# A change to a kernel

A Trainium2 kernel in Tile. Each change is traced through the code before it is run; then its result is given, and at the end why.

## The reference

~~~python
import math
import jax
import jax.numpy as jnp
from jax import lax
import numpy as np
D_MODEL = 1024
BATCH = 1
SEQ = 256
DEPTH = 4
CHUNK = 64
N_MIXERS = 3
N_A = (DEPTH + 2) // 3
N_B = (DEPTH + 1) // 3
N_C = DEPTH // 3
D_FF = 2816
EPS = 1e-6
NEG_INF = -1e30
HEADS_A = 16
HEAD_DIM_A = D_MODEL // HEADS_A
LEFT_CHUNKS = 8
BAND = (LEFT_CHUNKS + 1) * CHUNK
REL_CLIP = 128
GMLP_CHUNK = 128
D_GATE = D_MODEL
GMLP_GROUPS = 8
GMLP_GROUP_DIM = D_GATE // GMLP_GROUPS
HEADS_C = 8
HEAD_DIM_C = D_MODEL // (2 * HEADS_C)
Q_BLOCK = 128
kernel_name = 'hybrid_streaming_interleaved_block'
def rms_norm(x, g):
    xf = x.astype(jnp.float32)
    y = xf * lax.rsqrt(jnp.mean(xf * xf, axis=-1, keepdims=True) + EPS)
    return (y * g.astype(jnp.float32)).astype(x.dtype)
def swiglu(h, w_in, w_out):
    gate, up = jnp.split(h @ w_in, 2, axis=-1)
    return (jax.nn.silu(gate) * up) @ w_out
def mixer_a(h, w_qkv, rel_bias, w_o):
    B, S, D = h.shape
    nc = S // CHUNK
    pad = LEFT_CHUNKS * CHUNK
    q, k, v = jnp.split(h @ w_qkv, 3, axis=-1)
    q = q.reshape(B, nc, CHUNK, HEADS_A, HEAD_DIM_A).transpose(1, 0, 2, 3, 4)
    k = jnp.pad(k.reshape(B, S, HEADS_A, HEAD_DIM_A), ((0, 0), (pad, 0), (0, 0), (0, 0)))
    v = jnp.pad(v.reshape(B, S, HEADS_A, HEAD_DIM_A), ((0, 0), (pad, 0), (0, 0), (0, 0)))
    rel = jnp.clip(pad + jnp.arange(CHUNK)[:, None] - jnp.arange(BAND)[None, :], -REL_CLIP, REL_CLIP) + REL_CLIP
    bias = rel_bias.astype(jnp.float32)[:, rel]
    scale = HEAD_DIM_A ** -0.5
    def one_chunk(args):
        c, qc = args
        start = c * CHUNK
        kb = lax.dynamic_slice_in_dim(k, start, BAND, axis=1)
        vb = lax.dynamic_slice_in_dim(v, start, BAND, axis=1)
        s = jnp.einsum('bqhd,bkhd->bhqk', qc, kb).astype(jnp.float32) * scale + bias
        valid = (start - pad + jnp.arange(BAND)) >= 0
        s = jnp.where(valid, s, NEG_INF)
        p = jax.nn.softmax(s, axis=-1).astype(vb.dtype)
        return jnp.einsum('bhqk,bkhd->bqhd', p, vb)
    o = lax.map(one_chunk, (jnp.arange(nc), q))
    o = o.transpose(1, 0, 2, 3, 4).reshape(B, S, D)
    return o @ w_o
def mixer_b(h, w_in, ln_g, ln_b, w_s, b_s, w_o):
    B, S, _ = h.shape
    n = S // GMLP_CHUNK
    u, v = jnp.split(jax.nn.gelu(h @ w_in, approximate=False), 2, axis=-1)
    vf = v.astype(jnp.float32)
    mu = jnp.mean(vf, axis=-1, keepdims=True)
    var = jnp.mean(jnp.square(vf - mu), axis=-1, keepdims=True)
    v = ((vf - mu) * lax.rsqrt(var + EPS) * ln_g.astype(jnp.float32) + ln_b.astype(jnp.float32)).astype(h.dtype)
    v = v.reshape(B, n, GMLP_CHUNK, GMLP_GROUPS, GMLP_GROUP_DIM)
    causal = jnp.tril(jnp.ones((GMLP_CHUNK, GMLP_CHUNK), dtype=bool))
    w = jnp.where(causal[None], w_s, 0.0)
    sv = jnp.einsum('gts,bnsgc->bntgc', w, v) + b_s.T[None, None, :, :, None]
    y = u * sv.reshape(B, S, D_GATE)
    return y @ w_o
def mixer_c(h, w_qkv, lam, subln_g, w_o, lambda_init):
    B, S, D = h.shape
    nb = S // Q_BLOCK
    q, k, v = jnp.split(h @ w_qkv, 3, axis=-1)
    q = q.reshape(B, nb, Q_BLOCK, HEADS_C, 2, HEAD_DIM_C).transpose(1, 0, 2, 3, 4, 5)
    k = k.reshape(B, S, HEADS_C, 2, HEAD_DIM_C)
    v = v.reshape(B, S, HEADS_C, 2 * HEAD_DIM_C)
    lamf = lam.astype(jnp.float32)
    lam_full = jnp.exp(jnp.sum(lamf[0] * lamf[1])) - jnp.exp(jnp.sum(lamf[2] * lamf[3])) + lambda_init
    slopes = 2.0 ** (-8.0 * (jnp.arange(HEADS_C, dtype=jnp.float32) + 1.0) / HEADS_C)
    kpos = jnp.arange(S)
    scale = HEAD_DIM_C ** -0.5
    def one_block(args):
        blk, qblk = args
        qpos = blk * Q_BLOCK + jnp.arange(Q_BLOCK)
        dist = jnp.abs(qpos[:, None] - kpos[None, :]).astype(jnp.float32)
        alibi = -slopes[:, None, None] * dist
        allowed = kpos[None, :] < (qpos[:, None] // CHUNK + 1) * CHUNK
        s = jnp.einsum('bqhmd,bkhmd->bmhqk', qblk, k).astype(jnp.float32) * scale + alibi
        s = jnp.where(allowed, s, NEG_INF)
        p = jax.nn.softmax(s, axis=-1)
        a = p[:, 0] - lam_full * p[:, 1]
        return jnp.einsum('bhqk,bkhe->bqhe', a.astype(v.dtype), v)
    o = lax.map(one_block, (jnp.arange(nb), q))
    o = o.transpose(1, 0, 2, 3, 4).reshape(B, S, HEADS_C, 2 * HEAD_DIM_C)
    o = rms_norm(o, subln_g) * (1.0 - lambda_init)
    return o.reshape(B, S, D) @ w_o
def setup_inputs(seed: int = 0) -> dict:
    key = jax.random.key(seed)
    ks = jax.random.split(key, 20)
    def nrm(k, shape, scale):
        return jax.random.normal(k, shape, jnp.float32) * scale
    D = D_MODEL
    return {
        'x': nrm(ks[0], (BATCH, SEQ, D), 1.0),
        'norm_g': 1.0 + nrm(ks[1], (DEPTH, 6, D), 0.05),
        'ff1_w_in': nrm(ks[2], (DEPTH, D, 2 * D_FF), D ** -0.5),
        'ff1_w_out': nrm(ks[3], (DEPTH, D_FF, D), D_FF ** -0.5),
        'ff2_w_in': nrm(ks[4], (DEPTH, D, 2 * D_FF), D ** -0.5),
        'ff2_w_out': nrm(ks[5], (DEPTH, D_FF, D), D_FF ** -0.5),
        'a_w_qkv': nrm(ks[6], (N_A, D, 3 * D), D ** -0.5),
        'a_rel_bias': nrm(ks[7], (N_A, HEADS_A, 2 * REL_CLIP + 1), 0.5),
        'a_w_o': nrm(ks[8], (N_A, D, D), D ** -0.5),
        'b_w_in': nrm(ks[9], (N_B, D, 2 * D_GATE), D ** -0.5),
        'b_ln_g': 1.0 + nrm(ks[10], (N_B, D_GATE), 0.05),
        'b_ln_b': nrm(ks[11], (N_B, D_GATE), 0.05),
        'b_w_s': nrm(ks[12], (N_B, GMLP_GROUPS, GMLP_CHUNK, GMLP_CHUNK), GMLP_CHUNK ** -0.5),
        'b_b_s': 1.0 + nrm(ks[13], (N_B, GMLP_GROUPS, GMLP_CHUNK), 0.1),
        'b_w_o': nrm(ks[14], (N_B, D_GATE, D), D_GATE ** -0.5),
        'c_w_qkv': nrm(ks[15], (N_C, D, 3 * D), D ** -0.5),
        'c_lambda': nrm(ks[16], (N_C, 4, HEAD_DIM_C), 0.1),
        'c_subln_g': 1.0 + nrm(ks[17], (N_C, 2 * HEAD_DIM_C), 0.05),
        'c_w_o': nrm(ks[18], (N_C, D, D), D ** -0.5),
    }
def reference(x, norm_g, ff1_w_in, ff1_w_out, ff2_w_in, ff2_w_out, a_w_qkv, a_rel_bias, a_w_o, b_w_in, b_ln_g, b_ln_b, b_w_s, b_b_s, b_w_o, c_w_qkv, c_lambda, c_subln_g, c_w_o):
    for i in range(DEPTH):
        g = norm_g[i]
        x = x + 0.5 * rms_norm(swiglu(rms_norm(x, g[0]), ff1_w_in[i], ff1_w_out[i]), g[1])
        h = rms_norm(x, g[2])
        kind, j = i % N_MIXERS, i // N_MIXERS
        if kind == 0:
            m = mixer_a(h, a_w_qkv[j], a_rel_bias[j], a_w_o[j])
        elif kind == 1:
            m = mixer_b(h, b_w_in[j], b_ln_g[j], b_ln_b[j], b_w_s[j], b_b_s[j], b_w_o[j])
        else:
            lambda_init = 0.8 - 0.6 * math.exp(-0.3 * i)
            m = mixer_c(h, c_w_qkv[j], c_lambda[j], c_subln_g[j], c_w_o[j], lambda_init)
        x = x + rms_norm(m, g[3])
        x = x + 0.5 * rms_norm(swiglu(rms_norm(x, g[4]), ff2_w_in[i], ff2_w_out[i]), g[5])
    return x
_drawn_inputs = setup_inputs
def setup_inputs(seed=0):
    import zlib
    import numpy as np
    out = dict(_drawn_inputs(seed))
    spreads = {}
    factors = {'b_ln_g': 3.789, 'b_ln_b': 3.65}
    for name, (base, spread) in spreads.items():
        noise = np.random.default_rng([zlib.crc32(name.encode()), seed]).standard_normal(out[name].shape)
        drawn = base * np.exp(spread * noise) if base else spread * noise
        out[name] = jnp.asarray(drawn.astype(out[name].dtype))
    for name, factor in factors.items():
        out[name] = (out[name] * factor).astype(out[name].dtype)
    return out
~~~

## The kernel

This version passes the check below.

~~~python
import math
from contextlib import ExitStack
import concourse.bass as bass
import concourse.tile as tile
from concourse import mybir
from concourse._compat import with_exitstack
from concourse.masks import make_identity
F32 = mybir.dt.float32
BF16 = mybir.dt.bfloat16
F32R = mybir.dt.float32r
AF = mybir.ActivationFunctionType
ALU = mybir.AluOpType
AX = mybir.AxisListType
P = 128
D = 1024
S = 256
DEPTH = 4
KD = D // P
DFF = 2816
NJ = DFF // P
EPS = 1e-6
CHUNK = 64
HA = 16
HC = 8
LAMBDA_LAYER = 2
LAMBDA_INIT = 0.8 - 0.6 * math.exp(-0.3 * LAMBDA_LAYER)
WC = 2048
PIECE = 1024
SLOTS = 8
MASKED = -1e30
FAR = 1e32
@with_exitstack
def encoder_trunk_kernel(
    ctx: ExitStack,
    tc: tile.TileContext,
    x_t: bass.AP,
    gains: bass.AP,
    w: bass.AP,
    a_bias: bass.AP,
    b_ln_g: bass.AP,
    b_ln_b: bass.AP,
    b_ws: bass.AP,
    b_bs: bass.AP,
    c_lambda: bass.AP,
    c_subln: bass.AP,
    out: bass.AP,
):
    nc = tc.nc
    const = ctx.enter_context(tc.tile_pool(name="const", bufs=1))
    wpool = ctx.enter_context(tc.tile_pool(name="wpool", bufs=3))
    act = ctx.enter_context(tc.tile_pool(name="act", bufs=1))
    tmp = ctx.enter_context(tc.tile_pool(name="tmp", bufs=2))
    small = ctx.enter_context(tc.tile_pool(name="small", bufs=2))
    pp = ctx.enter_context(tc.tile_pool(name="pp", bufs=3, space=bass.MemoryType.PSUM))
    pst = ctx.enter_context(tc.tile_pool(name="pst", bufs=2, space=bass.MemoryType.PSUM))
    ctx.enter_context(
        tc.manual_schedule(engines={mybir.EngineType.PE, mybir.EngineType.DVE, mybir.EngineType.Activation})
    )
    class Stream:
        def __init__(self):
            self.pieces = {}
            self.raws = []
            self.now = 0
            self.split_next = 0
            self.allowed = SLOTS
            self.held = True
            self.pending = None
        def load(self):
            c = len(self.raws)
            raw = wpool.tile([P, WC], F32, tag="raw", name="w_raw")
            self.raws.append(raw)
            if c > 0:
                nc.sync.dma_start(raw, w[c])
        def split(self):
            i = self.split_next
            self.split_next += 1
            while len(self.raws) <= i // 2:
                self.load()
            raw = self.raws[i // 2][:, (i % 2) * PIECE:(i % 2 + 1) * PIECE]
            hi = wpool.tile([P, PIECE], F32R, tag="hi", name="w_hi", bufs=SLOTS)
            lo = wpool.tile([P, PIECE], F32R, tag="lo", name="w_lo", bufs=SLOTS)
            if i == 0:
                for a in range(0, PIECE, PIECE // 2):
                    self.high(raw, hi, slice(a, a + PIECE // 2))
                    self.low(raw, hi, lo, slice(a, a + PIECE // 2))
            else:
                self.high(raw, hi, slice(0, PIECE))
                self.settle()
                self.pending = (raw, hi, lo, slice(0, PIECE))
            if i % 2 == 1:
                self.raws[i // 2] = None
            self.pieces[i] = (hi, lo)
        def high(self, raw, hi, cols):
            nc.scalar.copy(hi[:, cols], raw[:, cols])
        def low(self, raw, hi, lo, cols):
            nc.vector.tensor_tensor(lo[:, cols], raw[:, cols], hi[:, cols].bitcast(F32), op=ALU.subtract)
        def settle(self):
            if self.pending:
                self.low(*self.pending)
                self.pending = None
        def pump(self, most=None):
            while not self.held and self.split_next < min(self.allowed, 2 * w.shape[0]) and most != 0:
                self.split()
                most = most and most - 1
        def peek(self, ahead=0):
            if self.now + ahead == self.split_next - 1:
                self.settle()
            return self.pieces[self.now + ahead]
        def done(self, n=1, most=None):
            for _ in range(n):
                del self.pieces[self.now]
                self.now += 1
                self.allowed += 1
            self.pump(most)
        def hold(self):
            self.held = True
        def resume(self):
            self.held = False
            self.pump()
    W = Stream()
    def mm3(o, ah, al, bh, bl, start, stop, skip=False):
        nc.tensor.matmul(o, ah, bh, start=start, stop=False, skip_group_check=skip)
        nc.tensor.matmul(o, al, bh, start=False, stop=False, skip_group_check=skip)
        nc.tensor.matmul(o, ah, bl, start=False, stop=stop, skip_group_check=skip)
    def pair():
        return pp.tile([P, 2, 512], F32, tag="pp", name="pp_t")
    def bank():
        return pst.tile([P, 512], F32, tag="pst", name="pst_t")
    xr = act.tile([P, KD, S], F32, tag="xr", name="xr")
    g_sb = const.tile([P, DEPTH, 6, KD], F32, name="g_sb")
    nc.scalar.dma_start(g_sb, gains)
    W.load()
    def load_x(a, b):
        nc.sync.dma_start(xr[:, a:b, :], x_t[:, a:b, :])
    def load_first(a, b):
        nc.sync.dma_start(W.raws[0][:, a:b], w[0][:, a:b])
    load_x(0, 2)
    load_first(0, PIECE // 2)
    load_first(PIECE // 2, PIECE)
    load_x(2, 5)
    load_x(5, KD)
    load_first(PIECE, WC)
    W.load()
    nc.scalar.preload_act_table(AF.Sqrt)
    ident = const.tile([P, P], F32, name="ident")
    make_identity(nc, ident)
    ones = const.tile([P, 2], F32, name="ones")
    nc.vector.memset(ones, 1.0)
    eps_t = const.tile([P, 1], F32, name="eps_t")
    nc.vector.memset(eps_t, EPS)
    filler = const.tile([P, S], BF16, name="filler")
    nc.vector.memset(filler, 1.0)
    for i in (1, 5):
        nc.vector.tensor_scalar_mul(g_sb[:, :, i, :], g_sb[:, :, i, :], 0.5)
    class Warm:
        def __init__(self):
            self.ps = pair()
        def __call__(self, n):
            for _ in range(n):
                nc.tensor.matmul(self.ps[:, 0, 0:S], filler[:, 0:P], filler, start=True, stop=True)
    def column_sums(ps, sq, first, last):
        for h in range(2):
            nc.tensor.matmul(
                ps[:, h:h + 1], sq[:, h * P:(h + 1) * P], ones[:, 0:1],
                start=(first and h == 0), stop=(last and h == 1), skip_group_check=True,
            )
    def inv_sqrt(srcs, n, scale):
        sd = small.tile([P, n], F32, tag=f"sd{n}", name="sd")
        for cols, src, bias in srcs:
            nc.scalar.activation(sd[:, cols], src, AF.Sqrt, bias=bias, scale=scale)
        r = small.tile([P, n], F32, tag=f"rs{n}", name="rs")
        nc.vector.reciprocal(r, sd)
        return r
    def spread(col, ps):
        nc.tensor.matmul(ps, col.broadcast_to([P, P]), ident, start=True, stop=True)
    def spread2(r):
        ps = bank()
        for h in range(2):
            spread(r[:, h:h + 1], ps[:, h * P:(h + 1) * P])
        return ps[:, 0:S]
    class Normed:
        def __init__(self, update, gain):
            self.h = act.tile([P, KD, S], F32R, tag="xh", name="xh")
            self.l = act.tile([P, KD, S], F32R, tag="xl", name="xl")
            acc = tmp.tile([P, 2, S], F32, tag="sqacc", name="sqacc", bufs=1)
            self.acc = acc
            groups = ((0, 1), (1, 2), (2, 4), (4, 6), (6, 8))
            update.multiply(*groups[0])
            for g, (a, b) in enumerate(groups):
                update.add(a, b)
                for k in range(a, b):
                    nc.scalar.activation(self.h[:, k, :], xr[:, k, :], AF.Copy, scale=gain[:, k:k + 1])
                if g > 1:
                    self.square(a - 2)
                if g > 0:
                    self.low(gain, *groups[g - 1])
                if g + 1 < len(groups):
                    update.multiply(*groups[g + 1])
            self.square(KD - 2)
            self.low(gain, *groups[-1])
            nc.vector.tensor_tensor(self.acc, self.acc, self.sq, op=ALU.add)
            nc.vector.tensor_tensor(self.acc[:, 0, :], self.acc[:, 0, :], self.acc[:, 1, :], op=ALU.add)
            W.resume()
        def square(self, a):
            if a == 0:
                nc.scalar.activation(self.acc, xr[:, 0:2, :], AF.Square)
                return
            if a > 2:
                nc.vector.tensor_tensor(self.acc, self.acc, self.sq, op=ALU.add)
            self.sq = tmp.tile([P, 2, S], F32, tag="sq2", name="sq2")
            nc.scalar.activation(self.sq, xr[:, a:a + 2, :], AF.Square)
        def low(self, gain, a, b):
            for k in range(a, b):
                nc.vector.scalar_tensor_tensor(
                    self.l[:, k, :], xr[:, k, :], gain[:, k:k + 1], self.h[:, k, :].bitcast(F32),
                    op0=ALU.mult, op1=ALU.subtract,
                )
        def sums(self, func, keep):
            ps = bank()
            column_sums(ps, self.acc[:, 0, :], True, True)
            if keep:
                self.bias = small.tile([P, 2], F32, tag="epsv", name="epsv", bufs=2)
                nc.vector.tensor_scalar(self.bias, ps[:, 0:2], EPS / D, EPS * EPS, op0=ALU.mult, op1=ALU.add)
            self.tok = inv_sqrt([(slice(0, 2), ps[:, 0:2], eps_t)], 2, 1.0 / D)
            nc.scalar.preload_act_table(func)
        def spread(self):
            ps = spread2(self.tok)
            self.bc = tmp.tile([P, S], F32, tag="rbc", name="rbc", bufs=1)
            nc.scalar.copy(self.bc, ps)
    class Branch:
        def __init__(self, gain):
            self.gain = gain
        def tile_done(self, d, ps):
            if d == 0:
                self.yg = act.tile([P, KD, S], F32, tag="yg", name="yg")
                self.acc = tmp.tile([P, S], F32, tag="ysq", name="ysq", bufs=1)
            sq = tmp.tile([P, S], F32, tag="sq1", name="sq1") if d > 0 else self.acc
            nc.scalar.activation(sq, ps, AF.Square)
            nc.scalar.activation(self.yg[:, d, :], ps, AF.Copy, scale=self.gain[:, d:d + 1])
            if d == KD - 1:
                self.ss = bank()
                column_sums(self.ss, self.acc, True, False)
                self.warm = Warm()
                self.warm(1)
                column_sums(self.ss, sq, False, True)
            elif d > 0:
                nc.vector.tensor_tensor(self.acc, self.acc, sq, op=ALU.add)
        def finish(self, pre=None):
            if pre is None:
                srcs = [(slice(0, 2), self.ss[:, 0:2], eps_t)]
            else:
                srcs = [(slice(h, h + 1), self.ss[:, h:h + 1], pre[:, h:h + 1]) for h in range(2)]
            f = inv_sqrt(srcs, 2, 1.0 / D)
            self.warm(8)
            fb = spread2(f)
            self.warm(12)
            return Update(self.yg, fb)
    class Update:
        def __init__(self, yg, fb):
            self.yg, self.fb, self.t = yg, fb, {}
        def multiply(self, a, b):
            t = tmp.tile([P, 2, S], F32, tag="upd", name="upd")[:, 0:b - a, :]
            nc.vector.tensor_tensor(
                t, self.yg[:, a:b, :], self.fb.unsqueeze(1).broadcast_to([P, b - a, S]), op=ALU.mult
            )
            self.t[a] = t
        def add(self, a, b):
            nc.vector.tensor_tensor(xr[:, a:b, :], xr[:, a:b, :], self.t.pop(a), op=ALU.add)
    LARGE = {"h0": 4 * D, "h1": 2 * D, "l0": 2 * D, "l1": 4 * D}
    def large(tag, shape, dtype=F32):
        t = act.tile([P, LARGE[tag]], dtype, tag=tag, name=tag)
        n = math.prod(shape)
        return t[:, 0:n].rearrange("p (a b) -> p a b", a=shape[0]) if len(shape) > 1 else t[:, 0:n]
    def blocks(piece):
        return [part.rearrange("p (k c) -> p k c", k=KD) for part in piece]
    def project_pair(n, together, between=lambda piece: None, finish=lambda ps: None):
        ps = pair()
        if together:
            ws = [blocks(W.peek(i)) for i in range(4)]
            for k in range(KD):
                for xs in (n.h, n.l):
                    for i in range(4):
                        o = ps[:, i // 2, i % 2 * S:(i % 2 + 1) * S]
                        for part in ws[i] if xs is n.h else ws[i][:1]:
                            nc.tensor.matmul(
                                o, part[:, k, :], xs[:, k, :], start=(k == 0 and i % 2 == 0 and xs is n.h and part is ws[i][0]),
                                stop=(k == KD - 1 and xs is n.l), skip_group_check=True,
                            )
            W.done(4, 2)
        else:
            for i in range(4):
                wh, wl = blocks(W.peek())
                for k in range(KD):
                    mm3(
                        ps[:, i // 2, i % 2 * S:(i % 2 + 1) * S], wh[:, k, :], wl[:, k, :], n.h[:, k, :], n.l[:, k, :],
                        start=(k == 0), stop=(k == KD - 1),
                    )
                between(i)
                if i == 3:
                    finish(ps)
                W.done(1, 2)
        return ps
    def ffn(l, which, update):
        n = Normed(update, g_sb[:, l, 4 * which, :])
        hs = [large(tag, (n, S), F32R) for tag, n in (("h0", 16), ("h1", 6), ("l0", 8), ("l1", 14))]
        def hidden(k, n=1):
            h, l = (hs[0], k) if k < 16 else (hs[1], k - 16), (hs[2], k) if k < 8 else (hs[3], k - 8)
            return [t[:, a:a + n, :] for t, a in (h, l)]
        first = l == 0 and which == 0
        def gate(jp, ps):
            gs = tmp.tile([P, 2, S], F32, tag="gs", name="gs")
            nc.vector.tensor_tensor(gs, ps[:, :, 0:S], n.bc.unsqueeze(1).broadcast_to([P, 2, S]), op=ALU.mult)
            nc.scalar.activation(gs, gs, AF.Silu)
            hf = tmp.tile([P, 2, S], F32, tag="hf", name="hf", bufs=3)
            nc.vector.tensor_tensor(hf, ps[:, :, S:2 * S], gs, op=ALU.mult)
            hh, hl = hidden(2 * jp, 2)
            nc.scalar.copy(hh, hf)
            nc.vector.tensor_tensor(hl, hf, hh.bitcast(F32), op=ALU.subtract)
        held = [None]
        def between(jp):
            def at(i):
                if jp == 1 and i == 0:
                    n.sums(AF.Silu, keep=True)
                if jp == 1 and i == 1:
                    n.spread()
                    gate(0, held[0])
            return at
        for jp in range(NJ // 2):
            ps = project_pair(n, jp == 0 and not first, between(jp))
            if jp == 0:
                held[0] = ps
            else:
                gate(jp, ps)
        nc.scalar.preload_act_table(AF.Sqrt)
        br = Branch(g_sb[:, l, 4 * which + 1, :])
        b = 0
        for d in range(KD):
            o = pair()[:, 0, 0:S]
            for k in range(NJ):
                wh, wl = blocks(W.peek())
                hh, hl = hidden(k)
                mm3(o, wh[:, b, :], wl[:, b, :], hh[:, 0, :], hl[:, 0, :], start=(k == 0), stop=(k == NJ - 1))
                b += 1
                if b == KD:
                    if d == KD - 1 and k == NJ - 1:
                        W.hold()
                    W.done()
                    b = 0
            br.tile_done(d, o)
        return br.finish(n.bias)
    def project_out(parts, gain, between=lambda k: None):
        br = Branch(gain)
        ws = [blocks(W.peek(e)) for e in range(4)]
        os = [ps[:, e, 0:S] for ps in (pair(), pair()) for e in range(2)]
        for k in range(KD):
            between(k)
            oh, ol = parts(k)
            for (wh, wl), o in zip(ws, os):
                nc.tensor.matmul(o, wh[:, k, :], oh, start=(k == 0), stop=False, skip_group_check=True)
                nc.tensor.matmul(o, wl[:, k, :], oh, start=False, stop=False, skip_group_check=True)
            for (wh, wl), o in zip(ws, os):
                nc.tensor.matmul(o, wh[:, k, :], ol, start=False, stop=(k == KD - 1), skip_group_check=True)
            if k >= 4:
                W.pump(1)
        W.done(4, 2)
        for d in range(4):
            br.tile_done(d, os[d])
        for d in range(4, KD):
            o = pair()[:, 0, 0:S]
            wh, wl = blocks(W.peek())
            for k in range(KD):
                oh, ol = parts(k)
                mm3(o, wh[:, k, :], wl[:, k, :], oh, ol, start=(k == 0), stop=(k == KD - 1))
            if d == KD - 1:
                W.hold()
            br.tile_done(d, o)
            W.done(1, 2 if d < KD - 2 else 0)
        return br.finish()
    def joined(early, outs):
        def parts(k, n=None):
            return [x[:, k % 4] if n is None else x[:, k % 4:k % 4 + n] for x in (early if k < 4 else outs)]
        return parts
    class Wide:
        def __init__(self, n, done):
            self.n, self.done = n, done
        def block(self, piece, kk):
            wh, wl = [part.rearrange("p (k c) -> p k c", k=2)[:, kk % 2, :] for part in piece]
            for xs, ws, first in ((self.n.h, wh, True), (self.n.h, wl, False), (self.n.l, wh, False)):
                for t in range(2):
                    nc.tensor.matmul(
                        self.ps[:, t, :], xs[:, kk, t * P:(t + 1) * P], ws,
                        start=(kk == 0 and first), stop=(kk == KD - 1 and xs is self.n.l), skip_group_check=True,
                    )
        def run(self, between=lambda q: None, most=2):
            self.ps = pair()
            for q in range(4):
                for kk in (2 * q, 2 * q + 1):
                    self.block(W.peek(), kk)
                if q == 3:
                    self.done()
                between(q)
                W.done(1, most)
    BLOCKS = ((0, 0), (1, 1), (1, 0))
    def scale_qk(n, ps):
        qk = tmp.tile([P, 4, S], F32, tag="qk", name="qk")
        nc.vector.tensor_tensor(
            qk, ps.rearrange("p e (u t) -> p (e u) t", u=2), n.bc.unsqueeze(1).broadcast_to([P, 4, S]), op=ALU.mult
        )
        return qk
    def scores(q, k):
        sc = pair()
        for n, (qt, kt) in enumerate(BLOCKS):
            for m in range(2):
                rows = slice(m * 64, (m + 1) * 64)
                nc.tensor.matmul(
                    sc[:, m, n * P:(n + 1) * P], q[rows, qt * P:(qt + 1) * P], k[rows, kt * P:(kt + 1) * P],
                    start=True, stop=True,
                )
        return sc
    def soft_exp(s, scale):
        nm = small.tile([P, 2, 2], F32, tag="nm", name="nm")
        nc.vector.tensor_reduce(nm[:, :, 0], s[:, :, 0:P], axis=AX.X, op=ALU.max, negate=True)
        nc.vector.tensor_reduce(nm[:, :, 1], s[:, :, P:3 * P], axis=AX.X, op=ALU.max, negate=True)
        if scale != 1.0:
            nc.vector.tensor_scalar_mul(nm, nm, scale)
        sums = small.tile([P, 2, 2], F32, tag="sums", name="sums")
        e = tmp.tile([P, 2, 3 * P], F32, tag="hf", name="ex", bufs=3)
        for m in range(2):
            for qt, cols in ((0, slice(0, P)), (1, slice(P, 3 * P))):
                nc.scalar.activation(
                    e[:, m, cols], s[:, m, cols], AF.Exp, bias=nm[:, m, qt:qt + 1], scale=scale,
                    accum_out=sums[:, m, qt:qt + 1],
                )
        return e, sums
    def inverse(sums):
        r = small.tile([P, 2, 2], F32, tag="rsum", name="rsum")
        nc.vector.reciprocal(r, sums)
        return r
    def transpose_probs(p, dst):
        ps = bank()
        for blk, at in ((0, 0), (2, 1), (1, 2)):
            nc.tensor.transpose(ps[:, at * P:(at + 1) * P], p[:, blk * P:(blk + 1) * P], ident)
        nc.scalar.copy(dst, ps[:, 0:3 * P])
    def attention(n, softmax, transposes, v_done, mix, prepare=lambda: None):
        wide = Wide(n, lambda: None)
        wide.run()
        ps_v = wide.ps
        qk, sc, pending, probs = {}, [], {}, {}
        def early(j):
            if j == 0:
                n.sums(AF.Exp, keep=False)
                v_done(0, ps_v)
            if j == 1:
                n.spread()
            if j == 2:
                prepare()
        def finish(t):
            probs[t] = pending.pop(t)()
        def quarter(i, j):
            if j == 0:
                sc.extend(scores(qk[i][:, 2 * e, :], qk[i][:, 2 * e + 1, :]) for e in range(2))
            if j in (1, 2) and i > 0:
                transposes(2 * i - 3 + j, probs.pop(2 * i - 3 + j))
            if j in (0, 1):
                pending[2 * i + j] = softmax(2 * i + j, sc.pop(0))
            if j in (1, 3):
                finish(2 * i + j // 2)
        def scaled(i):
            def at(ps):
                qk[i] = scale_qk(n, ps)
            return at
        project_pair(n, False, early, scaled(0))
        last = KD // 2 - 1
        for i in range(last):
            project_pair(n, False, lambda j: quarter(i, j), scaled(i + 1))
        def late(j):
            quarter(last, j)
            mix(j)
        wide.done = lambda: v_done(1, wide.ps)
        wide.run(late, 0)
        def rest():
            for e in range(2):
                transposes(2 * last + e, probs.pop(2 * last + e))
        return rest
    def mixer_a(l, i, update):
        n = Normed(update, g_sb[:, l, 2, :])
        pt = []
        for tag, heads in (("h0", 10), ("h1", 4)):
            t = large(tag, (heads, 3 * P))
            pt += [t[:, h, :] for h in range(heads)]
        t = act.tile([P, 2, 3 * P], F32, tag="yg", name="pt")
        pt += [t[:, h, :] for h in range(2)]
        rest = large("l1", (4 * D,))
        v = rest[:, 2 * D:4 * D].rearrange("p (t c) -> p t c", t=2)
        bias = [large("l0", (2 * D,)), rest[:, 0:2 * D]]
        bias = [b.rearrange("p (h b k) -> p h b k", h=HA // 2, b=2) for b in bias]
        for a in range(0, HA, 4):
            b = bias[a // 8][:, a % 8:a % 8 + 4]
            nc.scalar.dma_start(b, a_bias[i, :, a:a + 4])
            nc.gpsimd.memset(b[0:CHUNK, :, 0, CHUNK:P], MASKED)
        def softmax(t, sc):
            s = tmp.tile([P, 2, 3 * P], F32, tag="gs", name="s")
            b = bias[t // 4][:, 2 * t % 8:2 * t % 8 + 2]
            nc.vector.scalar_tensor_tensor(
                s[:, :, 0:P], sc[:, :, 0:P], 0.125, b[:, :, 0, :], op0=ALU.mult, op1=ALU.add
            )
            nc.vector.scalar_tensor_tensor(
                s[:, :, P:3 * P], sc[:, :, P:3 * P], 0.125, b.rearrange("p h b k -> p h (b k)"),
                op0=ALU.mult, op1=ALU.add,
            )
            ex, sums = soft_exp(s, 1.0)
            def finish():
                r = inverse(sums)
                for m in range(2):
                    nc.vector.tensor_scalar_mul(ex[:, m, 0:P], ex[:, m, 0:P], r[:, m, 0:1])
                    nc.vector.tensor_scalar_mul(ex[:, m, P:3 * P], ex[:, m, P:3 * P], r[:, m, 1:2])
                return ex
            return finish
        def transposes(t, ex):
            for m in range(2):
                transpose_probs(ex[:, m, :], pt[2 * t + m])
        def v_done(c, ps):
            for t in range(2):
                nc.scalar.activation(v[:, t, c * 512:(c + 1) * 512], ps[:, t, :], AF.Copy, scale=n.tok[:, t:t + 1])
        early, outs = [], []
        def apply(tp):
            ps = pair()
            for e in range(2):
                for m in range(2):
                    h = 2 * (tp + e) + m
                    rows, cols = slice(m * 64, (m + 1) * 64), slice(h * 64, (h + 1) * 64)
                    nc.tensor.matmul(ps[rows, e, 0:S], v[:, 0, cols], pt[h][:, 0:S], start=True, stop=False)
                    nc.tensor.matmul(ps[rows, e, P:S], v[:, 1, cols], pt[h][:, S:3 * P], start=False, stop=True)
            return ps[:, :, 0:S]
        parts = joined(early, outs)
        def split(tp, src):
            oh, ol = parts(tp, 2)
            nc.scalar.copy(oh, src)
            nc.vector.tensor_tensor(ol, src, oh.bitcast(F32), op=ALU.subtract)
        def mix(j):
            if j == 0:
                t = large("l0", (KD, S), F32R)
                early.extend((t[:, 0:4], t[:, 4:8]))
            if j in (0, 2):
                split(j, apply(j))
        def between(k):
            if k == 0:
                outs.extend(
                    act.tile([P, 4, S], F32R, tag=tag, name=name) for tag, name in (("xh", "oh"), ("xl", "ol"))
                )
            if k == 1:
                late()
            if k == 2:
                split(4, apply(4))
            if k == 3:
                split(6, apply(6))
            if k == 6:
                nc.scalar.preload_act_table(AF.Sqrt)
        late = attention(n, softmax, transposes, v_done, mix)
        return project_out(parts, g_sb[:, l, 3, :], between)
    def mixer_b(l, i, update):
        n = Normed(update, g_sb[:, l, 2, :])
        v = large("l0", (2, D))
        mb = large("l1", (4, D))
        lng, lnb = mb[:, 0, :], mb[:, 1, :]
        bs, ws = [mb[:, a, :].rearrange("p (g t) -> p g t", g=KD) for a in (2, 3)]
        nc.scalar.dma_start(ws, b_ws[i])
        nc.scalar.dma_start(lng, b_ln_g[i].unsqueeze(0).broadcast_to([P, D]))
        nc.scalar.dma_start(lnb, b_ln_b[i].unsqueeze(0).broadcast_to([P, D]))
        nc.scalar.dma_start(mb[:, 2, :], b_bs[i].unsqueeze(0).broadcast_to([P, D]))
        nc.gpsimd.affine_select(
            ws, ws, pattern=[[0, KD], [1, P]], compare_op=ALU.is_ge, fill=0.0, base=0, channel_multiplier=-1
        )
        st = small.tile([P, 2, 2, 6], F32, tag="bnst", name="bnst", bufs=1)
        mv = small.tile([P, 2, 2], F32, tag="mv", name="mv", bufs=1)
        def v_done(c, ps):
            for t in range(2):
                nc.scalar.activation(v[:, t, c * 512:(c + 1) * 512], ps[:, t, :], AF.Gelu, scale=n.tok[:, t:t + 1])
                nc.vector.bn_stats(st[:, t, c, :], v[:, t, c * 512:(c + 1) * 512])
        wide = Wide(n, lambda: None)
        wide.run()
        ps_v = wide.ps
        def between(q):
            if q == 0:
                n.sums(AF.Gelu, keep=False)
            if q == 1:
                n.spread()
                v_done(0, ps_v)
        wide.done = lambda: v_done(1, wide.ps)
        wide.run(between)
        for t in range(2):
            nc.vector.bn_aggr(mv[:, t, :], st[:, t, :, :])
        r = inv_sqrt([(slice(0, 2), mv[:, :, 1], eps_t)], 2, 1.0)
        nc.scalar.preload_act_table(AF.Gelu)
        us = act.tile([P, KD, S], F32, tag="yg", name="us")
        y = mb[:, 0:2, :].rearrange("p a (g t) -> p (a g) t", t=S)
        oh, ol = large("h0", (KD, S), F32R), large("h1", (KD, S), F32R)
        def split(jp):
            js = slice(2 * jp, 2 * jp + 2)
            nc.vector.tensor_tensor(y[:, js, :], y[:, js, :], us[:, js, :], op=ALU.mult)
            nc.scalar.copy(oh[:, js, :], y[:, js, :])
            nc.vector.tensor_tensor(ol[:, js, :], y[:, js, :], oh[:, js, :].bitcast(F32), op=ALU.subtract)
        def mix(jp):
            ps = pair()
            for e in range(2):
                g = 2 * jp + e
                for t in range(2):
                    nc.tensor.matmul(
                        ps[:, e, t * P:(t + 1) * P], v[:, t, g * P:(g + 1) * P], ws[:, g, :], start=True, stop=True
                    )
            for e in range(2):
                g = 2 * jp + e
                nc.vector.tensor_tensor(
                    y[:, g, :].rearrange("p (n t) -> p n t", n=2), ps[:, e, 0:S].rearrange("p (n t) -> p n t", n=2),
                    bs[:, g:g + 1, :].broadcast_to([P, 2, P]), op=ALU.add,
                )
        for jp in range(KD // 2):
            ps = pair()
            for e in range(2):
                wh, wl = blocks(W.peek())
                for k in range(KD):
                    mm3(ps[:, e, 0:S], wh[:, k, :], wl[:, k, :], n.h[:, k, :], n.l[:, k, :], start=(k == 0), stop=(k == KD - 1))
                if e == 0 and jp < 2:
                    t = jp
                    nc.vector.tensor_scalar(
                        v[:, t, :], v[:, t, :], mv[:, t, 0:1], r[:, t:t + 1], op0=ALU.subtract, op1=ALU.mult
                    )
                    nc.vector.tensor_tensor(v[:, t, :], v[:, t, :], lng, op=ALU.mult)
                    nc.vector.tensor_tensor(v[:, t, :], v[:, t, :], lnb, op=ALU.add)
                if jp >= 2:
                    mix(2 * (jp - 2) + e)
                    if (jp, e) != (3, 1):
                        split(2 * (jp - 2) + e)
                W.done(1, 2 if jp < 3 else 0)
            u = us[:, 2 * jp:2 * jp + 2, :]
            nc.vector.tensor_tensor(u, ps[:, :, 0:S], n.bc.unsqueeze(1).broadcast_to([P, 2, S]), op=ALU.mult)
            nc.scalar.activation(u, u, AF.Gelu)
        split(3)
        nc.scalar.preload_act_table(AF.Sqrt)
        return project_out(lambda k: (oh[:, k, :], ol[:, k, :]), g_sb[:, l, 3, :])
    def mixer_c(l, i, update):
        n = Normed(update, g_sb[:, l, 2, :])
        pt = large("h0", (HC, 3 * P))
        early, outs = large("h1", (KD, S), F32R), []
        early = [early[:, 0:4], early[:, 4:8]]
        v = large("l0", (2, D))
        mb = large("l1", (4 * D,))
        o = mb[:, 0:2 * D].rearrange("p (g t c) -> p g t c", g=4, t=2)
        dist = mb[:, 2 * D:2 * D + 3 * P].rearrange("p (b k) -> p b k", b=3)
        for b, (qt, kt) in enumerate(BLOCKS):
            nc.gpsimd.iota(
                dist[:, b, :], pattern=[[-1, P]], base=(qt - kt) * P, channel_multiplier=1,
                allow_small_or_imprecise_dtypes=True,
            )
        nc.scalar.activation(dist, dist, AF.Abs)
        nc.gpsimd.memset(dist[0:CHUNK, 0:2, CHUNK:P], FAR)
        lam_in = mb[:, 3 * D:3 * D + 2 * P]
        nc.scalar.dma_start(lam_in, c_lambda[i].unsqueeze(0).broadcast_to([P, 256]))
        lam_in = lam_in.rearrange("p (a b d) -> p a b d", a=2, b=2)
        lam_p = mb[:, 3 * D + 2 * P:3 * D + 3 * P].rearrange("p (a d) -> p a d", a=2)
        sub_g = small.tile([P, 1], F32, tag="sub_g", name="sub_g", bufs=1)
        nc.scalar.dma_start(sub_g, c_subln[i])
        lam = small.tile([P, 1], F32, tag="lam", name="lam", bufs=1)
        def prepare():
            nc.vector.tensor_tensor(lam_p, lam_in[:, :, 0, :], lam_in[:, :, 1, :], op=ALU.mult)
            lam_e = small.tile([P, 2], F32, tag="lam_e", name="lam_e", bufs=1)
            nc.vector.reduce_sum(lam_e, lam_p, axis=AX.X)
            nc.scalar.activation(lam_e, lam_e, AF.Exp)
            nc.vector.tensor_tensor(lam, lam_e[:, 0:1], lam_e[:, 1:2], op=ALU.subtract)
            nc.vector.tensor_scalar_add(lam, lam, LAMBDA_INIT)
            nc.vector.tensor_scalar_mul(sub_g, sub_g, 1.0 - LAMBDA_INIT)
        def softmax(h, sc):
            slope = 2.0 ** (-8.0 * (h + 1) / HC)
            s = tmp.tile([P, 2, 3 * P], F32, tag="gs", name="s")
            nc.vector.scalar_tensor_tensor(
                s, dist.rearrange("p b k -> p (b k)").unsqueeze(1).broadcast_to([P, 2, 3 * P]), -8.0 * slope,
                sc[:, :, 0:3 * P], op0=ALU.mult, op1=ALU.add,
            )
            ex, sums = soft_exp(s, 0.125)
            def finish():
                r = inverse(sums)
                rl = small.tile([P, 2], F32, tag="rl", name="rl")
                nc.vector.tensor_scalar_mul(rl, r[:, 1, :], lam)
                for qt, cols in ((0, slice(0, P)), (1, slice(P, 3 * P))):
                    nc.vector.tensor_scalar_mul(ex[:, 1, cols], ex[:, 1, cols], rl[:, qt:qt + 1])
                    nc.vector.scalar_tensor_tensor(
                        ex[:, 0, cols], ex[:, 0, cols], r[:, 0, qt:qt + 1], ex[:, 1, cols], op0=ALU.mult, op1=ALU.subtract
                    )
                return ex
            return finish
        def transposes(h, ex):
            transpose_probs(ex[:, 0, :], pt[:, h, :])
        def v_done(c, ps):
            for t in range(2):
                nc.scalar.activation(v[:, t, c * 512:(c + 1) * 512], ps[:, t, :], AF.Copy, scale=n.tok[:, t:t + 1])
        def apply(g):
            ps = pair()[:, :, 0:2 * P]
            for t in range(2):
                for e in range(2):
                    cols = slice((2 * g + e) * P, (2 * g + e + 1) * P)
                    dst = ps[:, t, e * P:(e + 1) * P]
                    nc.tensor.matmul(dst, pt[:, 2 * g + e, t * P:(t + 1) * P], v[:, 0, cols], start=True, stop=(t == 0))
                    if t == 1:
                        nc.tensor.matmul(dst, pt[:, 2 * g + e, S:3 * P], v[:, 1, cols], start=False, stop=True)
            sq = tmp.tile([P, 2, 2 * P], F32, tag="upd", name="sqo")
            nc.scalar.activation(sq, ps, AF.Square)
            nc.scalar.copy(o[:, g], ps)
            nc.vector.reduce_sum(ss[:, 4 * g:4 * g + 4], sq.rearrange("p t (e c) -> p (t e) c", e=2), axis=AX.X)
        def normed(a, b):
            r = inv_sqrt([(slice(0, 4 * (b - a)), ss[:, 4 * a:4 * b], eps_t)], 4 * (b - a), 1.0 / P)
            for g in range(a, b):
                og = o[:, g].rearrange("p t (e c) -> p (t e) c", e=2)
                rg = r[:, 4 * (g - a):4 * (g - a) + 4]
                nc.vector.tensor_tensor(og, og, rg.unsqueeze(2).broadcast_to([P, 4, P]), op=ALU.mult)
        parts = joined(early, outs)
        def split(g):
            ps = bank()
            for e in range(2):
                for t in range(2):
                    nc.tensor.transpose(ps[:, (2 * e + t) * P:(2 * e + t + 1) * P], o[:, g, t, e * P:(e + 1) * P], ident)
            oh, ol = parts(2 * g, 2)
            ps = ps.rearrange("p (e t) -> p e t", e=2)
            nc.scalar.activation(oh, ps, AF.Copy, scale=sub_g)
            nc.vector.scalar_tensor_tensor(ol, ps, sub_g, oh.bitcast(F32), op0=ALU.mult, op1=ALU.subtract)
        def mix(j):
            if j < 2:
                apply(j)
            if j == 2:
                nc.scalar.preload_act_table(AF.Sqrt)
                normed(0, 2)
            if j == 3:
                split(0)
                split(1)
        def between(k):
            if k == 0:
                outs.extend(
                    act.tile([P, 4, S], F32R, tag=tag, name=name) for tag, name in (("xh", "oh"), ("xl", "ol"))
                )
            if k == 1:
                apply(2)
                late()
            if k == 2:
                apply(3)
                normed(2, 3)
                normed(3, 4)
            if k == 3:
                split(2)
            if k == 5:
                split(3)
        ss = small.tile([P, 16], F32, tag="sso", name="sso", bufs=1)
        late = attention(n, softmax, transposes, v_done, mix, prepare)
        return project_out(parts, g_sb[:, l, 3, :], between)
    mixers = (mixer_a, mixer_b, mixer_c)
    def update(a, b):
        if a in (1, 2):
            W.split()
    update.multiply = lambda a, b: None
    update.add = update
    for l in range(DEPTH):
        update = ffn(l, 0, update)
        update = mixers[l % 3](l, l // 3, update)
        update = ffn(l, 1, update)
    update.multiply(0, 2)
    for a in range(0, KD, 2):
        if a + 2 < KD:
            update.multiply(a + 2, a + 4)
        update.add(a, a + 2)
        nc.sync.dma_start(out[:, a:a + 2, :], xr[:, a:a + 2, :])
def _lay_out(i):
    import numpy as np
    def rows(a):
        return np.ascontiguousarray(a)
    def narrow(w):
        return w.reshape(KD, P, KD // 2, 2, P).transpose(2, 1, 3, 0, 4).reshape(-1, P, WC)
    def wide(w):
        return w.reshape(2, 4, P, 2, 512).transpose(3, 0, 2, 1, 4).reshape(-1, P, WC)
    def two(w, tiles):
        return w.reshape(KD, P, 2, tiles, P).transpose(3, 1, 2, 0, 4).reshape(-1, P, WC)
    def deep(w):
        return w.reshape(NJ, P, KD, P).transpose(2, 0, 1, 3).reshape(-1, 16, P, P).transpose(0, 2, 1, 3).reshape(-1, P, WC)
    def attn(w):
        v = wide(w[:, 2 * D:])
        return [v[:2], two(w[:, :2 * D], KD), v[2:]]
    parts = []
    for l in range(DEPTH):
        j = l // 3
        parts += [two(i["ff1_w_in"][l], NJ), deep(i["ff1_w_out"][l])]
        if l % 3 == 0:
            parts += attn(i["a_w_qkv"][j]) + [narrow(i["a_w_o"][j])]
        elif l % 3 == 1:
            parts += [wide(i["b_w_in"][j][:, D:]), narrow(i["b_w_in"][j][:, :D]), narrow(i["b_w_o"][j])]
        else:
            parts += attn(i["c_w_qkv"][j]) + [narrow(i["c_w_o"][j])]
        parts += [two(i["ff2_w_in"][l], NJ), deep(i["ff2_w_out"][l])]
    rel = np.arange(P)[:, None] - np.arange(P)[None, :]
    rel = np.stack([np.clip(rel, -128, 128), np.clip(rel + P, -128, 128)], axis=1) + 128
    bias = i["a_rel_bias"][:, :, rel].transpose(0, 2, 1, 3, 4)
    return {
        "x_t": rows(i["x"].reshape(S, KD, P).transpose(2, 1, 0)),
        "gains": rows(i["norm_g"].reshape(DEPTH, 6, KD, P).transpose(3, 0, 1, 2)),
        "w": np.concatenate(parts),
        "a_bias": rows(bias),
        "b_ln_g": rows(i["b_ln_g"]),
        "b_ln_b": rows(i["b_ln_b"]),
        "b_ws": rows(i["b_w_s"].transpose(0, 3, 1, 2)),
        "b_bs": rows(i["b_b_s"].reshape(-1, D)),
        "c_lambda": rows(i["c_lambda"].reshape(-1, 256)),
        "c_subln": rows(i["c_subln_g"].reshape(-1, P, 1)),
    }
def kernel(**inputs):
    import numpy as np
    import concourse.bacc as bacc
    from concourse.bass_utils import run_bass_kernel_spmd
    laid = _lay_out({k: np.asarray(v) for k, v in inputs.items()})
    nc = bacc.Bacc("TRN2", target_bir_lowering=False, num_devices=1)
    arrays, args = {}, []
    for name, a in laid.items():
        arrays[f"in_{name}"] = a
        args.append(nc.dram_tensor(f"in_{name}", a.shape, mybir.dt.from_np(a.dtype), kind="ExternalInput").ap())
    args.append(nc.dram_tensor("out_y", (P, KD, S), F32, kind="ExternalOutput").ap())
    with tile.TileContext(nc) as tc:
        encoder_trunk_kernel(tc, *args)
    r = run_bass_kernel_spmd(nc, [arrays], core_ids=[0])
    y = r.results[0]["out_y"]
    return np.ascontiguousarray(y.transpose(2, 1, 0)).reshape(1, S, D)
~~~

## The check

Each version is built for the chip and then run in the instruction-level simulator with its race detector on. The run must end, and the outputs must be finite and agree with the reference within bounds. A version can fail by a data race, a semaphore race, a deadlock, NaN or inf, wrong values, a read of memory that it has not written, or a refusal by the build. The simulator fills memory that was never written with NaN and refuses most reads of bytes that still belong to an earlier tile. Tile gives a tile its slot at its first write; tiles of one tag take their slots in the order in which the code first writes them, while other ready work may be reordered; a deadlock over slots is found when the kernel is built.

## Change 1, to the kernel above

~~~diff
--- before.py
+++ after.py
@@ -111,6 +111,8 @@
                 del self.pieces[self.now]
                 self.now += 1
                 self.allowed += 1
+            if most == 0:
+                self.settle()
             self.pump(most)
         def hold(self):
             self.held = True
@@ -362,9 +364,9 @@
                 nc.tensor.matmul(o, wh[:, k, :], ol, start=False, stop=(k == KD - 1), skip_group_check=True)
             if k >= 4:
                 W.pump(1)
-        W.done(4, 2)
         for d in range(4):
             br.tile_done(d, os[d])
+        W.done(4, 2)
         for d in range(4, KD):
             o = pair()[:, 0, 0:S]
             wh, wl = blocks(W.peek())
@@ -629,12 +631,13 @@
                     nc.vector.tensor_tensor(v[:, t, :], v[:, t, :], lnb, op=ALU.add)
                 if jp >= 2:
                     mix(2 * (jp - 2) + e)
-                    if (jp, e) != (3, 1):
-                        split(2 * (jp - 2) + e)
-                W.done(1, 2 if jp < 3 else 0)
+                    if jp + e < 4:
+                        split(jp - 2 + e)
+                W.done(1, 2 if jp < 2 else 0)
             u = us[:, 2 * jp:2 * jp + 2, :]
             nc.vector.tensor_tensor(u, ps[:, :, 0:S], n.bc.unsqueeze(1).broadcast_to([P, 2, S]), op=ALU.mult)
             nc.scalar.activation(u, u, AF.Gelu)
+        split(2)
         split(3)
         nc.scalar.preload_act_table(AF.Sqrt)
         return project_out(lambda k: (oh[:, k, :], ol[:, k, :]), g_sb[:, l, 3, :])
@@ -661,13 +664,14 @@
         sub_g = small.tile([P, 1], F32, tag="sub_g", name="sub_g", bufs=1)
         nc.scalar.dma_start(sub_g, c_subln[i])
         lam = small.tile([P, 1], F32, tag="lam", name="lam", bufs=1)
+        eps_s = small.tile([P, 4, 2, 2], F32, tag="eps_s", name="eps_s", bufs=1)
         def prepare():
             nc.vector.tensor_tensor(lam_p, lam_in[:, :, 0, :], lam_in[:, :, 1, :], op=ALU.mult)
             lam_e = small.tile([P, 2], F32, tag="lam_e", name="lam_e", bufs=1)
             nc.vector.reduce_sum(lam_e, lam_p, axis=AX.X)
             nc.scalar.activation(lam_e, lam_e, AF.Exp)
-            nc.vector.tensor_tensor(lam, lam_e[:, 0:1], lam_e[:, 1:2], op=ALU.subtract)
-            nc.vector.tensor_scalar_add(lam, lam, LAMBDA_INIT)
+            nc.vector.tensor_tensor(lam, lam_e[:, 1:2], lam_e[:, 0:1], op=ALU.subtract)
+            nc.vector.tensor_scalar_add(lam, lam, -LAMBDA_INIT)
             nc.vector.tensor_scalar_mul(sub_g, sub_g, 1.0 - LAMBDA_INIT)
         def softmax(h, sc):
             slope = 2.0 ** (-8.0 * (h + 1) / HC)
@@ -678,13 +682,15 @@
             )
             ex, sums = soft_exp(s, 0.125)
             def finish():
-                r = inverse(sums)
-                rl = small.tile([P, 2], F32, tag="rl", name="rl")
-                nc.vector.tensor_scalar_mul(rl, r[:, 1, :], lam)
+                r = small.tile([P, 2], F32, tag="rl", name="rl")
+                nc.vector.reciprocal(r, sums[:, 1, :])
+                nc.vector.scalar_tensor_tensor(r, r, lam, sums[:, 0, :], op0=ALU.mult, op1=ALU.mult)
+                nc.vector.scalar_tensor_tensor(
+                    eps_s[:, h // 2, :, h % 2], sums[:, 0, :], P * EPS, sums[:, 0, :], op0=ALU.mult, op1=ALU.mult
+                )
                 for qt, cols in ((0, slice(0, P)), (1, slice(P, 3 * P))):
-                    nc.vector.tensor_scalar_mul(ex[:, 1, cols], ex[:, 1, cols], rl[:, qt:qt + 1])
                     nc.vector.scalar_tensor_tensor(
-                        ex[:, 0, cols], ex[:, 0, cols], r[:, 0, qt:qt + 1], ex[:, 1, cols], op0=ALU.mult, op1=ALU.subtract
+                        ex[:, 0, cols], ex[:, 1, cols], r[:, qt:qt + 1], ex[:, 0, cols], op0=ALU.mult, op1=ALU.add
                     )
                 return ex
             return finish
@@ -707,7 +713,10 @@
             nc.scalar.copy(o[:, g], ps)
             nc.vector.reduce_sum(ss[:, 4 * g:4 * g + 4], sq.rearrange("p t (e c) -> p (t e) c", e=2), axis=AX.X)
         def normed(a, b):
-            r = inv_sqrt([(slice(0, 4 * (b - a)), ss[:, 4 * a:4 * b], eps_t)], 4 * (b - a), 1.0 / P)
+            cols = slice(4 * a, 4 * b)
+            eps = eps_s.rearrange("p g t e -> p (g t e)")
+            nc.vector.tensor_tensor(ss[:, cols], ss[:, cols], eps[:, cols], op=ALU.add)
+            r = inv_sqrt([(slice(0, 4 * (b - a)), ss[:, cols], 0.0)], 4 * (b - a), 1.0 / P)
             for g in range(a, b):
                 og = o[:, g].rearrange("p t (e c) -> p (t e) c", e=2)
                 rg = r[:, 4 * (g - a):4 * (g - a) + 4]
~~~

### Trace

1. Hunks, in order.
- `Stream.done`: with `most == 0`, `self.settle()` now emits the pending `low` (DVE; reads `raw` and `hi`, writes `lo`).
- `project_out`: `W.done(4, 2)` moves after the four `tile_done` calls (tags `hi`, `lo`, `raw`; PSUM pairs in `os`).
- `mixer_b`: the split call becomes `if jp + e < 4: split(jp - 2 + e)`; `most` is 0 from `jp == 2`; `split(2)` is added after the loop (`y`, `us`, `oh`, `ol`).
- `mixer_c`: new tile `eps_s` [P,4,2,2], 64 bytes per partition.
- `prepare`: `lam` changes sign.
- `finish`: `rl` replaces `rsum` in this mixer, `eps_s` is written, and the two probability maps are combined without dividing by the first sum.
- `normed`: adds `eps_s` into `ss`, then calls `inv_sqrt` with bias 0.0.

2. `settle` in `done`. `pending` holds the last split piece, i-1 relative to the next. Its `hi` was written by `self.high(raw, hi, slice(0, PIECE))` in the same `split`, and its `raw` was loaded there. Could the piece be lowered twice? `self.pending = None` after `self.low(*self.pending)` closes that. Could a later `peek` miss the low? `peek` calls `settle` only for the newest piece, and every older piece was settled by the next `split`. An earlier low is only earlier. With `hold()` set, as at `d == KD - 1`, the low is emitted before the next `Normed` instead of at `resume`; it touches no tile of `Normed`. Closed.

3. Are enough pieces split when `mixer_b` reaches `project_out`? `W.resume()` pumps with no limit, so `split_next = now + 8`. Each `done(1, 2)` in `wide.run` and in jp = 0, 1 raises `allowed` by one and splits one, keeping 8 ahead. For jp = 2 and 3 four `done(1, 0)` calls follow: 7, 6, 5, 4 ahead. `ws = [blocks(W.peek(e)) for e in range(4)]` needs `now` to `now + 3`, which exist. The last is `split_next - 1`, so `peek` would settle it; it is settled already. Exactly enough.

4. `project_out` from there. At k = 4, 5, 6, 7 `W.pump(1)` splits four pieces: `split_next = now + 8`. These take the `hi`/`lo` slots of the four pieces already deleted, whose last reader was an earlier matmul. After `tile_done(0..3)`, `W.done(4, 2)` moves `now` by 4 and splits two, so 6 are ahead. d = 4: peek, one done, two splits, 7 ahead. d = 5: 8 ahead. d = 6 and 7 use 0: 6 ahead at the end. Every `W.peek()` finds its piece. The moved ACT copies wait only on work emitted earlier, so no cycle arises. `raw` has three slots; the new raw c needs c-3, and the pending low reads c-1 at worst. Closed.

5. PSUM pairs in the moved region: `os` takes two of three `pp` slots, and `pair()` at d = 4 takes the third. `tile_done(0..3)` reads `os` before that. No new holder appears. Closed.

6. The split call in `mixer_b`, run by hand. `mix(m)` writes `y` groups 2m and 2m+1. `split(m)` executes `y[:, js, :] = y[:, js, :] * us[:, js, :]` in place with `js = slice(2m, 2m + 2)`, then makes `oh` and `ol`.
- (jp, e) = (2, 0): `mix(0)`; 2 < 4, `split(0)`. `us[0:2]` was written at the end of jp = 0.
- (2, 1): `mix(1)`; 3 < 4, `split(1)`, on groups 2 and 3. `us[2:4]` is written.
- (3, 0): `mix(2)`; `jp + e` = 3 < 4, and `jp - 2 + e` = 1, so `split(1)` again.
- (3, 1): `mix(3)`; 4 < 4 is false, nothing.
- After the loop: `split(2)`, `split(3)`.

7. Is the second `split(1)` harmless? It would be if `y[:, 2:4]` were rewritten in between. The only write of `y` at (3, 0) before it is `mix(2)`, groups 4 and 5. So `y[:, 2:4]` already holds sv·u, and the in-place multiply makes it sv·u². `nc.scalar.copy(oh[:, js, :], y[:, js, :])` and the subtraction then overwrite `oh` and `ol` with that. The reference has `y = u * sv`. Groups 2 and 3 of 8, that is 256 of 1024 gate channels, enter `b_w_o` with an extra factor gelu(u).

8. Size of the error. u is gelu of values of about unit scale, often near 0 or negative, so u² differs from u in size and sign. sv carries `b_ln_g` scaled by 3.789. A quarter of the contraction is wrong; `rms_norm` afterwards rescales the sum but cannot restore its direction. Layer 1's mixer branch is added to `x` at full weight, so the error is of the order of the branch. All values remain finite: products of moderate numbers.

9. Does the double split also cause a race or deadlock? Both run on DVE and ACT in emitted order, and Tile tracks RAW, WAR and WAW across engines and supplies the semaphores. `oh` and `ol` have single tiles with no new slot. `us[:, 4:6]` for the late `split(2)` is written at the end of jp = 2. Closed.

10. `mixer_c` arithmetic. `lam` = exp(s1) - exp(s0) - init = -lam_full. `r` = (1/sum1)·lam·sum0, so `ex[:, 0]` = e0 - lam_full·e1·sum0/sum1 = sum0·a. The output is scaled by sum0, so its squares carry sum0². Eps must be P·EPS·sum0² before the 1/P scale: `sums[:, 0, :], P * EPS, sums[:, 0, :]` gives that. Index: `eps_s[:, h // 2, :, h % 2]` flattens to 4g + 2t + e, matching `sq.rearrange("p t (e c) -> p (t e) c", e=2)` into `ss[:, 4g...]`. Correct.

11. Are `eps_s` bytes written before being read? `normed(0, 2)` at `mix(2)` reads columns 0 to 7, heads 0 to 3, finished in quarters i = 0, 1. `normed(2, 3)` and `normed(3, 4)` run at k = 2, after heads 6 and 7 finish in `quarter(last, j)`. `sums` has two slots and at most two softmaxes pend. All new operands are SBUF fp32 starting at partition 0 on DVE. The 0.0 bias is an immediate, which the Trainium skill allows for ACTIVATE. Closed.

12. Weighing. The stream accounting, the moved `done` and the `mixer_c` rewrite hold. The repeated `split(1)` at (3, 0) is certain on every schedule, since it is fixed by the emitted program, and it raises no hazard or NaN first. The forecast is a run that ends with finite outputs that disagree with the reference.

Verdict before the run: it gives wrong values (chance of passing: 3 in 100).

### Result

The version gave wrong values.

~~~text
output 0 (1, 256, 1024): relative error 2.022e-01 (under 2e-2 is asked for); farthest at (0, 34, 314): -0.00912708044052124 for -3.367236614227295
~~~

## Trying a fix

Steps 6 and 7 find it: the repeated `split(1)` at (3, 0). The message's relative error of 2.022e-01 against the allowed 2e-2, with finite values at (0, 34, 314), fits it. The repair must run each split once.

~~~diff
--- before.py
+++ after.py
@@ -632,6 +632,6 @@
                 if jp >= 2:
                     mix(2 * (jp - 2) + e)
-                    if jp + e < 4:
-                        split(jp - 2 + e)
+                    if jp == 2:
+                        split(e)
                 W.done(1, 2 if jp < 2 else 0)
             u = us[:, 2 * jp:2 * jp + 2, :]
~~~

At jp 2 the condition now emits `split(0)` and `split(1)`, each just after its `mix`; at jp 3 it emits none, and the two calls after the loop cover the rest. Every group of `y` meets `us` once. No tile or slot is added, and piece counts stay at four ahead on entering `project_out`. The remaining risk is a numeric slip in the `mixer_c` rewrite hidden by the large error; its index and scale arithmetic checks out. Chance of passing: 95 in 100.

The patched version passed the check.

The pass confirms that running each split once brings the output within bounds, and that the `mixer_c` rewrite, the later `W.done(4, 2)` and the early settle pass in the same run; none was tested alone, and the patched version was not run on a chip. The patch cures the fault. It adds no order and gives up no part of the change: `split(2)` and `split(3)` stay after the loop. After `mix(2)` would also serve for `split(2)`.

## Why change 1 failed

The deciding rule comes from the code: an in-place product may be applied only once per write of its operand, and `split` multiplies `y` in place. Before the change `split` took the same index as `mix`, `2 * (jp - 2) + e`, with (3, 1) left to the `split(3)` after the loop, so each split followed its own `mix` and ran once. A chip would execute the same second multiply, so it would be harmed too (not run).

The trace in hindsight. The forecast was right. Step 6 decided it by running the four turns by hand, and step 7 showed that nothing rewrites `y[:, 2:4]` in between. One detail in step 7 is false: "with an extra factor gelu(u)". `us` already holds the Gelu output, so the extra factor is u itself, as the same step's sv·u² says. Step 2 is also loose where it says that the `raw` of a piece was loaded in the same `split`: an odd piece uses the second half of a tile already loaded for the even piece before it, and the first two tiles come from the direct `W.load()` calls. Step 2 also places the early low of `project_out` under `hold()` at `d == KD - 1`; the `done(1, 0)` at d = 6 already emits it, before `W.hold()` is called, and nothing is pending at d = 7. The conclusion of step 2 depends on neither point. Recounted and right: 7, 6, 5, 4 pieces ahead in step 3; 6, 7, 8, then 6 in step 4; columns 0 to 7 for heads 0 to 3 in step 11. No second fault was named, and none showed: the patched version keeps the `eps_s` arithmetic of step 10 as it was and passed within the bounds. No step rested on left-out lines.

To carry over. When calls to an in-place helper are regrouped across a nested loop, list the index of every call, including those after the loop, and check that each index occurs exactly once per write of the data it multiplies.
